# A change to a kernel

A Trainium2 kernel in raw Bass. Each change is traced through the code before it is run; then its result is given, and at the end why.

## The inputs

From the reference program:

~~~python
D_MODEL = 1024
BATCH = 1
SEQ = 256
DEPTH = 2
A_HEAD_DIM = 64
A_Q_HEADS = 8
A_KV_HEADS = 2
WINDOW = 128
ROPE_THETA = 10000.0
B_HEADS = 4
B_HEAD_DIM = 128
B_CONV = 4
B_CHUNK = 64
LRU_WIDTH = D_MODEL
LRU_BLOCKS = 4
LRU_CONV = 4
LRU_C = 8.0
D_FF = 4 * D_MODEL
A_Q_W = A_Q_HEADS * A_HEAD_DIM
A_KV_W = A_KV_HEADS * A_HEAD_DIM
B_W = B_HEADS * B_HEAD_DIM
HYB_SPLITS = (A_Q_W, A_KV_W, A_KV_W, 3 * B_W, B_W, B_HEADS, B_HEADS)
HYB_PROJ = A_Q_W + 2 * A_KV_W + 4 * B_W + 2 * B_HEADS
MIX_W = A_Q_W + B_W
N_HYB = (DEPTH + 1) // 2
N_REC = DEPTH // 2
DN_ALPHA = (2 * DEPTH) ** 0.25
DN_BETA = (8 * DEPTH) ** -0.25
LN_EPS = 1e-5
NORM_EPS = 1e-6
GRID_W = 64
CTX_LEN = 256
D_FF_2 = 4 * D_MODEL
N_MOD = 6
MLA_HEADS = 8
QK_NOPE = 64
QK_ROPE = 32
QK_DIM = QK_NOPE + QK_ROPE
V_DIM = 64
MLA_WIDTH = MLA_HEADS * V_DIM
Q_LORA = 256
KV_LORA = 128
AXIS_DIM = QK_ROPE // 2
Q_BLOCK = 128
SM_SCALE = 1.0 / math.sqrt(QK_DIM)
CONF_WIDTH = 256
CONF_K = 31
SC_WIDTH = 256
SC_K = 3
def setup_inputs(seed=0):
    out = dict(first_inputs(seed))
    for name, value in second_inputs(seed + 1).items():
        if name != "x":
            out[name + "_2"] = value
    return out
def setup_inputs(seed=0):
    import zlib
    import numpy as np
    out = dict(_drawn_inputs(seed))
    spreads = {}
    factors = {'hyb_sinks': 8.0,
     'hyb_a_log': 3.805,
     'hyb_norm_w': 8.0,
     'rec_conv_b': 3.165,
     'rec_b_a': 8.0,
     'rec_b_x': 8.0,
     'g_post_mix_2': 2.843,
     'g_post_mlp_2': 2.924,
     'g_q_2': 8.0,
     'g_kv_2': 3.548,
     'conf_dw_b_2': 7.486,
     'conf_ln_g_2': 4.164,
     'conf_ln_b_2': 8.0,
     'g_branch_2': 2.721}
    for name, (base, spread) in spreads.items():
        noise = np.random.default_rng([zlib.crc32(name.encode()), seed]).standard_normal(out[name].shape)
        drawn = base * np.exp(spread * noise) if base else spread * noise
        out[name] = __import__('jax').numpy.asarray(drawn.astype(out[name].dtype))
    for name, factor in factors.items():
        out[name] = (out[name] * factor).astype(out[name].dtype)
    return out
~~~

## The kernel

This version passes the check below. Parts that the changes do not touch are left out, as marked.

~~~python
import math
import numpy as np
import concourse.bass as bass
from concourse import mybir
F32 = mybir.dt.float32
F32R = mybir.dt.float32r
ALU = mybir.AluOpType
ACT = mybir.ActivationFunctionType
AX = mybir.AxisListType
P = 128
D = 1024
KT = D // P
SEQ = 256
CTX = 256
TB = SEQ + CTX
D_FF = 4096
DEPTH = 2
QUARTERS = D_FF // D
# ... lines 19 to 21 left out
A_DH = 64
# ... lines 23 to 27 left out
HEADS = 8
QK = 96
NOPE = 64
DV = 64
# ... lines 32 to 39 left out
BANKS = 4
HYB_IN = 22
GATES = 4
L2_IN = 14
# ... lines 44 to 90 left out
def _columns(widths):
    at, out = 0, {}
# ... lines 93 to 98 left out
def program(nc, xT_in, ctxT_in, weights, params_in, shared_in, hyb_in, out):
    psum = nc.alloc_psum_tensor("psum", [P, 8, 512], F32)
# ... lines 101 to 106 left out
    x_hi = nc.alloc_sbuf_tensor("x_hi", [P, KT, TB], F32R)
    x_lo = nc.alloc_sbuf_tensor("x_lo", [P, KT, TB], F32R)
    par = nc.alloc_sbuf_tensor("par", [P, N_PARAMS], F32)
    shared = nc.alloc_sbuf_tensor("shared", [P, N_SHARED], F32)
    ones = nc.alloc_sbuf_tensor("ones", [P, P], F32)
    eps = nc.alloc_sbuf_tensor("eps", [P, 2], F32)
    stat = nc.alloc_sbuf_tensor("stat", [P, TB], F32)
    rstd = nc.alloc_sbuf_tensor("rstd", [P, TB], F32)
# ... lines 115 to 118 left out
    mod_sums = nc.alloc_sbuf_tensor("mod_sums", [P, 2 * MOD_UNITS], F32)
    LAM_AT = (nc.sbuf_base + 31) // 32 * 32
    nc.alloc_sbuf_tensor("lam_place", [P, 6, KT], F32)
    SOFT_AT = (nc.sbuf_base + 31) // 32 * 32
    nc.alloc_sbuf_tensor("soft_place", [P, 4, 32], F32)
    Y0 = (nc.sbuf_base + 63) // 64 * 64
    Y_BYTES = KT * TB * 4
    M0 = Y0 + Y_BYTES
    END = nc.sbuf_usable_end
    class Region:
        def __init__(self, start, end):
            self.at, self.end = start, end
        def __call__(self, name, shape, dtype=F32):
            n = 4 * int(np.prod(shape[1:]))
            t = nc.alloc_sbuf_tensor_at(name, shape, dtype, offset=self.at)
            self.at += (n + 31) // 32 * 32
            assert self.at <= self.end, (name, self.at, self.end)
            return t
# ... lines 137 to 192 left out
    def sc(name, n=P):
        return shared[:, SCOL[name]:SCOL[name] + n]
    ident = sc("ident")
    def bc(ap, n):
        return ap.unsqueeze(1).broadcast_to([P, n, ap.shape[1]])
    def bank(b, n=512):
        return psum[:, b, 0:n]
    def cells(b, n, w):
        return psum[:, b:b + (n * w + 511) // 512, :].rearrange("p b c -> p (b c)")[:, 0:n * w].rearrange("p (n w) -> p n w", w=w)
# ... lines 202 to 207 left out
    consts_set, split_hi, x_ready = sem("consts_set"), sem("split_hi"), sem("x_ready")
    pe_step, act_step, dve_step = sem("pe_step"), sem("act_step"), sem("dve_step")
    flags = {}
    def flag(name):
        if name not in flags:
            flags[name] = sem(name)
        return flags[name]
    class Link:
        def __init__(self, engine, step):
            self.engine, self.step, self.count = engine, step, 0
        def __call__(self, instruction):
            instruction.then_inc(self.step, 1)
            self.count += 1
            self.engine.wait_ge(self.step, self.count)
    now = {"exp": False}
    def exp_set():
        if not now["exp"]:
            nc.scalar.preload_act_table_set("natural_log_exp_and_others")
            now["exp"] = True
# ... lines 227 to 233 stand in the diff
                                hi_ring[:, u % SPLIT_SLOTS, :].bitcast(F32), ALU.subtract).then_inc(lo_ready, 1)
    def next_lo(dve, u):
        if u + LEAD < UNITS and u + LEAD not in AFTER_MODS:
            lo_split(dve, u + LEAD)
    def first_los(dve, u):
        for v in range(u, u + LEAD):
            lo_split(dve, v)
    def unit(pe, u, hi, lo, T, first=None, n=None, turn=None):
# ... lines 242 to 247 left out
        for k in range(KT):
            if first:
                first(k)
# ... lines 251 to 255 left out
    def first_units(pe, u, hi, lo, T, first, n=None, turn=lambda u: u // BANKS, order=range(KT)):
        n = u if n is None else n
        pe.wait_ge(lo_ready, n + FIRST)
        for v in range(u, u + FIRST):
            pe.wait_ge(drained[v % BANKS], turn(v))
        for k in order:
            first(k)
            for v in range(u, u + FIRST):
                s = v % SPLIT_SLOTS
                w_hi, w_lo = hi_ring[:, s, k * P:(k + 1) * P], lo_ring[:, s, k * P:(k + 1) * P]
                nc.tensor.matmul(bank(v % BANKS, T), w_hi, hi[:, k, 0:T], start=(k == order[0]), stop=False)
                nc.tensor.matmul(bank(v % BANKS, T), w_hi, lo[:, k, 0:T], start=False, stop=False)
                last = nc.tensor.matmul(bank(v % BANKS, T), w_lo, hi[:, k, 0:T], start=False, stop=(k == order[-1]))
                if k == order[-1]:
                    last.then_inc(unit_done, 1)
# ... lines 271 to 295 left out
    def wait_unit(engine, u, n=None):
        engine.wait_ge(unit_done, (u if n is None else n) + 1)
    def wait_drained(engine, u, turn=None):
# ... lines 299 to 310 left out
    def mods(pe, place):
        for m in MOD_RANGE[place]:
            g, half = divmod(m, 2)
# ... lines 314 to 317 left out
            if half == 0 and i == 0 and b in SUMS_TAKEN[1:]:
                pe.wait_ge(flag("sums_taken"), SUMS_TAKEN.index(b))
# ... lines 320 to 329 left out
    def next_mods(dve, place):
        for b in batch_ends(place):
# ... lines 332 to 334 left out
            nc.vector.tensor_copy(mod_rows[:, :], psum[:, MODBANK, ROWS_AT:ROWS_AT + 2 * P]).then_inc(flag("rows_read"), 1)
    def next_mods_act(act, place):
        for b in batch_ends(place):
            act.wait_ge(mod_done, 2 * BATCH_AT[b + 1])
            act.wait_ge(flag("batch_turned"), b)
            nc.scalar.activation(mod_rows[:, :], psum[:, MODBANK, ROWS_AT:ROWS_AT + 2 * P], ACT.Copy).then_inc(flag("rows_read"), 1)
# ... lines 341 to 359 left out
    def hyb_pe(pe):
# ... lines 361 to 367 left out
        for u in range(HYB_IN):
            unit(pe, u, x_hi, x_lo, SEQ, first=(lambda k: pe.wait_ge(x_ready, k + 1)) if u == 0 else None)
            if u == 5:
                pe.wait_ge(hyb_loaded, 16)
                pe.wait_ge(flag("log_decay"), 1)
                nc.tensor.matmul(psum[:, 4, 16:24], hc("tri"), row(G_STEP), start=True, stop=True).then_inc(flag("cumsum"), 1)
# ... lines 374 to 511 left out
        first_units(pe, U_HOUT, x_hi, x_lo, SEQ, lambda k: pe.wait_ge(flag("merged"), 1 if k >= 4 else 2), order=LATE_FIRST)
# ... lines 513 to 515 left out
    def hyb_act(act, link):
# ... lines 517 to 521 left out
        for k in range(KT):
            nc.scalar.activation(x_hi[:, k, 0:SEQ], x[:, k, 0:SEQ], ACT.Copy).then_inc(split_hi, 1)
        exp_set()
        nc.scalar.activation(row(EXP_A, 0, 4), pcol("a_log", 0, 4), ACT.Exp).then_inc(flag("exp_abs"), 1)
        def silu(i):
# ... lines 527 to 529 left out
            if i < 8:
# ... lines 531 to 533 left out
                nc.scalar.activation(h_sq[:, i % 4, :], h_conv[:, i, :], ACT.Square).then_inc(flag("conv_squares"), 1)
# ... lines 535 to 544 left out
        for u in range(HYB_IN):
            wait_unit(act, u)
            if u < HYB_TILES:
                nc.scalar.activation(h_pad[:, u, B_TAPS - 1:], bank(u % BANKS, SEQ), ACT.Copy).then_inc(drained[u % BANKS], 1)
                if 1 <= u <= 4:
                    silu(u - 1)
            elif u < 17:
                nc.scalar.activation(h_qk[:, u - 12, :], bank(u % BANKS, SEQ), ACT.Copy).then_inc(drained[u % BANKS], 1)
            elif u == 17:
                nc.scalar.activation(h_vT[:, :], bank(u % BANKS, SEQ), ACT.Copy).then_inc(drained[u % BANKS], 1)
# ... lines 555 to 585 left out
        nc.scalar.activation(h_v[:, :, :], cells(0, 2, P), ACT.Copy).then_inc(flag("v_rows_read"), 1)
        act.wait_ge(flag("AT_ps"), 1)
        nc.scalar.activation(h_AT[:, :, :], cells(5, PAIRS, P), ACT.Copy).then_inc(flag("AT_ready"), 1)
        act.wait_ge(flag("qkT_ps"), 1)
        nc.scalar.activation(h_qkT[:, :, :], cells(3, PAIRS, P), ACT.Copy).then_inc(flag("qkT_ready"), 1)
        for level in range(1, len(DN_BLOCKS)):
            for dst, b, done, ready in ((h_Q, 0, "MT_ps", "MT_ready"), (h_TT, 5, "TT_ps", "TT_ready")):
                for part, half in enumerate(HALVES):
                    act.wait_ge(flag(done), 2 * level + part - 1)
                    nc.scalar.activation(dst[:, half[0]:half[-1] + 1, :], cells(b + part, PAIRS // 2, P), ACT.Copy).then_inc(flag(ready), 1)
        act.wait_ge(flag("u_ps"), 1)
        nc.scalar.activation(h_u[:, :, :], cells(0, PAIRS, P), ACT.Copy).then_inc(flag("u_ready"), 1)
        act.wait_ge(flag("S_ps"), 1)
        nc.scalar.activation(h_S[:, :, :], cells(3, 4, P), ACT.Copy).then_inc(flag("S_ready"), 1)
        act.wait_ge(flag("o_ps"), 1)
        nc.scalar.activation(h_sq[:, :, :], cells(5, 4, SEQ), ACT.Square).then_inc(flag("o_squares"), 1)
# ... lines 602 to 606 left out
        for f in range(2):
# ... lines 608 to 617 left out
            nc.scalar.activation(h_pT[:, :, :].rearrange("p t c -> p (t c)").rearrange("p (j c) -> p j c", c=P), cells(2, 12, P),
                                 ACT.Copy).then_inc(flag("a_pT_ready"), 1)
            if f == 0:
                act.wait_ge(flag("o_gated"), 1)
                nc.scalar.activation(x_hi[:, 4:8, 0:SEQ], h_o, ACT.Copy).then_inc(flag("merged_hi"), 1)
        act.wait_ge(flag("a_out_ps"), 2)
        nc.scalar.activation(x_hi[:, 0:4, 0:SEQ], cells(5, 4, SEQ), ACT.Copy).then_inc(flag("merged_hi"), 1)
    def hyb_dve(dve, link):
# ... lines 626 to 632 left out
        for k in range(KT):
            dve.wait_ge(split_hi, k + 1)
            nc.vector.tensor_tensor(x_lo[:, k, 0:SEQ], x[:, k, 0:SEQ], x_hi[:, k, 0:SEQ].bitcast(F32), ALU.subtract).then_inc(x_ready, 1)
# ... lines 636 to 757 left out
        for f in range(2):
# ... lines 759 to 769 left out
            if f:
                dve.wait_ge(flag("merged_hi"), 1)
                nc.vector.tensor_tensor(x_lo[:, 4:8, 0:SEQ], h_o, x_hi[:, 4:8, 0:SEQ].bitcast(F32), ALU.subtract).then_inc(flag("merged"), 1)
# ... lines 773 to 783 left out
        nc.vector.tensor_tensor(x_lo[:, 0:4, 0:SEQ], cells(5, 4, SEQ), x_hi[:, 0:4, 0:SEQ].bitcast(F32),
                                ALU.subtract).then_inc(flag("merged"), 1)
# ... lines 786 to 814 left out
    def norm_pe(pe, n, T, mean=None):
        if mean:
            for k in range(KT):
                wait_drained(pe, mean[1] + k)
# ... lines 819 to 827 left out
    def norm_rstd_act(act, link, n, T, e):
# ... lines 829 to 832 left out
        nc.scalar.activation(rstd[:, 0:T], stat[:, 0:T], ACT.Exp, scale=-0.5).then_inc(flag("norm_rstd"), 1)
    def squares_act(act, n, T, src, name, at, place=None):
        for k in range(KT):
            act.wait_ge(flag(name), at + k + 1)
            nc.scalar.activation(sq[:, k, 0:T], src[:, k, 0:T], ACT.Square).then_inc(flag("norm_sq"), 1)
# ... lines 838 to 844 left out
    def scaled_act(act, s, T, to, gain, bias, place=None):
        for c, (a, b) in enumerate(chunks(T)):
# ... lines 847 to 853 left out
            nc.scalar.activation(x_hi[:, a:b, 0:T], to[:, a:b, 0:T], ACT.Copy).then_inc(split_hi, b - a)
        if place:
            next_mods_act(act, place)
    def scaled_dve(dve, s, T, src, to):
        def lo(a, b):
            dve.wait_ge(split_hi, KT * (s + 1) + b)
            nc.vector.tensor_tensor(x_lo[:, a:b, 0:T], to[:, a:b, 0:T], x_hi[:, a:b, 0:T].bitcast(F32), ALU.subtract).then_inc(x_ready, b - a)
# ... lines 861 to 868 left out
    def split_dve(dve, s, k, T, src):
        dve.wait_ge(split_hi, KT * (s + 1) + k + 1)
        nc.vector.tensor_tensor(x_lo[:, k, 0:T], src[:, k, 0:T], x_hi[:, k, 0:T].bitcast(F32), ALU.subtract).then_inc(x_ready, 1)
    def split_act(act, s, T, src):
        for k in range(KT):
            act.wait_ge(flag("normed_f32"), KT * s + k + 1)
            nc.scalar.activation(x_hi[:, k, 0:T], src[:, k, 0:T], ACT.Copy).then_inc(split_hi, 1)
    def context_squares_act(act):
        act.wait_ge(ctx_loaded, 16)
        for k in range(KT):
            nc.scalar.activation(ctx_sq[:, k, CONTEXT], x[:, k, CONTEXT], ACT.Square).then_inc(flag("ctx_squares"), 1)
    def context_rstd_act(act, link):
# ... lines 881 to 884 left out
        nc.scalar.activation(rstd[:, CONTEXT], stat[:, CONTEXT], ACT.Exp, scale=-0.5).then_inc(flag("ctx_rstd"), 1)
    def context_scaled_act(act, link, blocks):
        for k in blocks:
# ... lines 888 to 890 left out
            nc.scalar.activation(x_hi[:, k, CONTEXT], y[:, k, CONTEXT], ACT.Copy).then_inc(flag("ctx_hi"), 1)
    def context_scaled_dve(dve, k):
        if k == 0:
            dve.wait_ge(flag("ctx_rstd"), 1)
        if k < KT:
            nc.vector.tensor_tensor(normed[:, k % 2, CONTEXT], x[:, k, CONTEXT], rstd[:, CONTEXT], ALU.mult).then_inc(flag("ctx_normed"), 1)
# ... lines 897 to 902 left out
    def modulated_act(act, s, T, l, part, place=None):
        scaled_act(act, s, T, y, lambda k, i: coef[:, l, part + 1, k, i:i + 1], lambda k, i: coef[:, l, part, k, i:i + 1], place)
    def layer_norm_dve(dve, link, n, ln, g, b, s, ahead):
        T = SEQ
# ... lines 907 to 933 left out
    def mlp_pe(pe, m, base, T, s):
        with pe.Fori(0, QUARTERS) as i:
            turn = lambda u: i * 4 + u // BANKS
            first_units(pe, base, x_hi, x_lo, T, lambda k: pe.wait_ge(x_ready, KT * (s + 1) + k + 1), i * 16 + base, turn)
            for u in range(base + FIRST, base + KT):
                unit(pe, u, x_hi, x_lo, T, n=i * 16 + u, turn=turn(u))
            for j in range(KT):
                u = base + KT + j
                unit(pe, u, hid_hi, hid_lo, T,
                     first=(lambda k: pe.wait_ge(flag("hidden_ready"), i * KT + (KT * QUARTERS * m + k + 1))) if j == 0 else None,
                     n=i * 16 + u, turn=turn(u))
    def mlp_act(act, link, m, base, T):
        for i in range(QUARTERS):
            for j in range(KT):
# ... lines 948 to 953 left out
                nc.scalar.activation(hid_hi[:, j, 0:T], relu[:, j % 2, 0:T], ACT.Square).then_inc(flag("hidden_hi"), 1)
            if m == 1 and i in (1, 2):
                context_scaled_act(act, link, range(4 * (i - 1), 4 * i))
    def mlp_dve(dve, link, m, base, T):
        for i in range(QUARTERS):
            first = base + 2 * KT * i
# ... lines 960 to 987 left out
    def rec_pe(pe, s):
        first_units(pe, U_REC, x_hi, x_lo, SEQ, lambda k: pe.wait_ge(x_ready, KT * (s + 1) + k + 1))
# ... lines 990 to 1016 left out
        first_units(pe, U_ROUT, x_hi, x_lo, SEQ, lambda k: pe.wait_ge(x_ready, KT * (s + 2) + k + 1))
        for u in range(U_ROUT + FIRST, U_ROUT + KT):
            unit(pe, u, x_hi, x_lo, SEQ)
    def rec_act(act, link, s):
# ... lines 1021 to 1024 left out
        for k in range(KT + 1):
            if k < KT:
                u = U_REC + k
                wait_unit(act, u)
                nc.scalar.activation(r_pad[:, k, B_TAPS - 1:], bank(u % BANKS, SEQ), ACT.Copy).then_inc(drained[u % BANKS], 1)
            if k:
                act.wait_ge(flag("r_conv"), k)
                nc.scalar.activation(r_hi[:, k - 1, :], r_x[:, k - 1, :], ACT.Copy).then_inc(flag("r_hi_ready"), 1)
# ... lines 1033 to 1066 left out
    def rec_dve(dve, link, s):
# ... lines 1068 to 1120 left out
        for k in range(KT):
# ... lines 1122 to 1125 left out
            next_lo(dve, u)
    PAD = CONF_K // 2
    r = Region(M0, END)
    c_conf = r("c_conf", [P, 2, TB])
    c_u_at = r.at
    c_u = r("c_u", [P, 2, 2, SEQ + 2 * PAD])
    c_sc = r("c_sc", [P, 2, TB])
    c_ch = r("c_ch", [P, 2, 2, SEQ + 2])
    c_b = r("c_b", [P, 2, TB])
    c_K = r("c_K", [P, HEADS, TB])
    c_Q_at = r.at
    c_Q = r("c_Q", [P, HEADS, TB])
    c_att_sq = Region(c_Q_at, END)("c_att_sq", [P, 4, TB])
    c_sq = Region(c_u_at, END)("c_sq", [P, 2, TB])
    r = Region(Y0, M0)
    c_kv = r("c_kv", [P, TB])
    c_kr = r("c_kr", [P, TB])
    c_q = r("c_q", [P, 2, TB])
    c_o = r("c_o", [P, 4, TB])
    r = Region(X0, X0 + 2 * KT * TB * 4)
    c_qh = r("c_qh", [P, 2, TB], F32R)
    c_ql = r("c_ql", [P, 2, TB], F32R)
# ... lines 1148 to 1163 stand in the diff
            self.base = U_L2 + l * L2_UNITS
            self.T = TB if l == 0 else SEQ
            self.S = self.T // SEQ
            self.split = 4 + 3 * l
            self.norm = 4 + 4 * l
# ... lines 1169 to 1176 stand in the diff
    def l2_pe(pe, L):
        l, T, S = L.l, L.T, L.S
        done = FIRST if l else EARLY
        if l:
            first_units(pe, L.base, x_hi, x_lo, T, lambda k: pe.wait_ge(x_ready, KT * (L.split + 1) + k + 1))
        else:
            lat_halves(pe, L.base, lambda k: pe.wait_ge(x_ready, KT * (L.split + 1) + k + 1))
        for j, name in enumerate(ORDER):
            if j >= done:
                unit(pe, L.base + j, x_hi, x_lo, L.width(name))
            if j == KV_SUM:
# ... lines 1188 to 1190 left out
                nc.tensor.matmul(bank(4, TB), ones[:, :], c_sq3[:, 0, :], start=True, stop=True).then_inc(flag("kvq_sum"), 1)
                wait_drained(pe, L.base + ORDER.index("kr"))
                nc.tensor.matmul(psum[0:QK, 6, 0:SEQ], sc("rot2")[0:QK, 0:QK], c_kr[0:QK, 0:SEQ], start=True,
                                 stop=True).then_inc(flag("kr_rot"), 1)
            if j == Q_SUM:
                pe.wait_ge(flag("kvq_sq"), 3 * l + 3)
                nc.tensor.matmul(bank(5, T), ones[:, :], c_sq3[:, 1, 0:T], start=True, stop=False)
                nc.tensor.matmul(bank(5, T), ones[:, :], c_sq3[:, 2, 0:T], start=False, stop=True).then_inc(flag("kvq_sum"), 1)
        for u in range(L.base + L2_IN - BANKS, L.base + L2_IN):
            wait_drained(pe, u)
        job = L.jobs * l
        def place(j):
            if j >= job + BANKS:
                pe.wait_ge(flag("job_read"), j - BANKS + 1)
            return psum[:, j % BANKS, :]
        u = L.base + L2_IN
# ... lines 1207 to 1209 left out
        for h in range(HEADS):
# ... lines 1211 to 1213 left out
            nc.tensor.matmul(o, w_hi, c_kl[:, :], start=False, stop=False)
            nc.tensor.matmul(o, w_lo, c_kh[:, :], start=False, stop=True).then_inc(flag("job_done"), 1)
        for t in range(4):
            o = place(job + HEADS + t)
            c = slice(t * P, (t + 1) * P)
            w_hi, w_lo = (ring[:, s, 512:1024] for ring in (hi_ring, lo_ring))
# ... lines 1220 to 1225 stand in the diff
            pe.wait_ge(lo_ready, u + 1)
            pe.wait_ge(flag("q_split"), 2 * l + 2)
            for h in range(4):
                o = place(job + HEADS + 4 + 4 * half + h)[0:QK, 0:T]
                for k in range(2):
                    c = (2 * h + k) * QK
                    w_hi, w_lo = hi_ring[:, s, c:c + QK], lo_ring[:, s, c:c + QK]
                    nc.tensor.matmul(o, w_hi, c_qh[:, k, 0:T], start=(k == 0), stop=False)
# ... lines 1234 to 1248 stand in the diff
            st, h = L.heads[i]
            first, n = keys(st)
            if i == 4:
                pe.wait_ge(flag("q_rotated"), 2 * l + 2)
            if i >= 2:
                pe.wait_ge(flag("p_exp"), 2 * (L.at + i - 1))
            for b in range(2):
                q = c_Q[0:QK, h, st * SEQ + b * P:st * SEQ + (b + 1) * P]
                last = nc.tensor.matmul(psum[:, 2 * (i % 2) + b, 0:n * P], q, c_K[0:QK, h, first * P:(first + n) * P], start=True, stop=True)
            last.then_inc(flag("s_ps"), 1)
        def turned(i):
            n = keys(L.heads[i][0])[1]
            if i:
                pe.wait_ge(flag("pT_ready"), L.at + i)
            pe.wait_ge(flag("p_ready"), L.at + i + 1)
            for k in range(n):
# ... lines 1265 to 1300 stand in the diff
                last.then_inc(flag("sc_sum"), 1)
# ... lines 1302 to 1324 stand in the diff
        l, T, S = L.l, L.T, L.S
        for j, name in enumerate(ORDER):
            u = L.base + j
            i = int(name[1]) if name[1] in "01" else 0
            if j in (KV_SUM + 1, Q_SUM + 1):
# ... lines 1330 to 1337 left out
                nc.scalar.activation(rstd[:, 0:W], stat[:, 0:W], ACT.Exp, scale=-0.5).then_inc(flag("kvq_rstd"), 1)
# ... lines 1339 to 1342 left out
            dst, f = {"g": (c_conf[:, i, 0:W], ACT.Sigmoid), "c": (c_sc[:, i, 0:W], ACT.Copy), "b": (c_b[:, i, 0:W], ACT.Copy),
                      "q": (c_q[:, i, 0:W], ACT.Copy), "k": ((c_kv if name == "kv" else c_kr)[:, 0:W], ACT.Copy)}[name[0]]
            if name in ("kv", "q0", "q1"):
                n = ("kv", "q0", "q1").index(name)
                nc.scalar.activation(c_sq3[:, n, 0:W], bank(u % BANKS, W), ACT.Square).then_inc(flag("kvq_sq"), 1)
# ... lines 1348 to 1350 left out
        wait_unit(act, L.base + L2_IN - 1)
        act.wait_ge(flag("kvq_normed"), 3 * l + 1)
        nc.scalar.activation(c_kh[:, :], c_kv[:, :], ACT.Copy).then_inc(flag("kvq_hi"), 1)
        for k in range(2):
            act.wait_ge(flag("kvq_normed"), 3 * l + 2 + k)
            nc.scalar.activation(c_qh[:, k, 0:T], c_q[:, k, 0:T], ACT.Copy).then_inc(flag("kvq_hi"), 1)
        for j in range(L.jobs):
            ends = (HEADS + 3, HEADS + 7, HEADS + 11)
            if j in ends:
                wait_unit(act, L.base + L2_IN + ends.index(j))
            else:
                act.wait_ge(flag("job_done"), (L.jobs - 3) * l + j + 1 - sum(j > e for e in ends))
            src = psum[:, j % BANKS, :]
            if j < HEADS:
                args = c_K[0:NOPE, j, :], src[0:NOPE, 0:TB]
            elif j < HEADS + 4:
                args = c_v[:, j - HEADS, :], src
            else:
                args = c_Q[0:QK, j - HEADS - 4, 0:T], src[0:QK, 0:T]
            nc.scalar.activation(*args, ACT.Copy).then_inc(flag("job_read"), 1)
        act.wait_ge(flag("job_read"), L.jobs * (l + 1))
        for i in range(3):
            act.sem_inc(drained[(L.base + L2_IN + i) % BANKS], 1)
        def exp(i):
            n = 4 if L.heads[i][0] == 0 else 2
            act.wait_ge(flag("s_max"), L.at + i + 1)
            if i >= 2:
                act.wait_ge(flag("pT_ps"), L.at + i - 1)
            for b in range(2):
                c = slice(2 * i + b, 2 * i + b + 1)
                exp_set()
# ... lines 1382 to 1401 stand in the diff
                exp_set()
                nc.scalar.activation(c_rstd[:, 0:T], c_stat[:, 0:T], ACT.Exp, scale=-0.5).then_inc(flag("sc_rstd"), 1)
            if step == "silu":
                for i in range(2):
                    act.wait_ge(flag("conf_scaled"), 2 * l + i + 1)
                    other_set()
# ... lines 1408 to 1442 stand in the diff
        for k in range(KT):
            u = L.base + L2_IN + 3 + k
            wait_unit(act, u)
            link(nc.scalar.activation(y[:, k, 0:T], bank(u % BANKS, T), ACT.Copy))
            nc.scalar.activation(sq[:, k, 0:T], bank(u % BANKS, T), ACT.Square).then_inc(flag("norm_sq"), 1)
            act.wait_ge(flag("norm_sq"), KT * (L.norm + 1) + k + 1)
            act.sem_inc(drained[u % BANKS], 1)
    def merged(k, T):
        return c_o[:, k, 0:T] if k < 4 else (c_conf[:, k - 4, 0:T] if k < 6 else c_sc[:, k - 6, 0:T])
    tap_done = []
    def l2_dve(dve, link, L):
        l, T, S = L.l, L.T, L.S
# ... lines 1455 to 1460 left out
        def split(ap):
            return ap.rearrange("p (s t) -> p s t", s=S)
        R = slice(NOPE, QK)
        cos2, sin2 = sc("cos2", SEQ)[R, :], sc("sin2", SEQ)[R, :]
        taps = []
        def conf_tap(i, j):
            acc, src = split(c_conf[:, i, 0:T]), c_u[:, i, 0:S, j:j + SEQ]
# ... lines 1468 to 1471 left out
        def sc_tap(i, j):
            acc, src = split(c_sc[:, i, 0:T]), c_ch[:, i, 0:S, j:j + SEQ]
# ... lines 1474 to 1478 left out
        def do_taps(n):
            for _ in range(min(n, len(taps))):
                f, i, j = taps.pop(0)
                other = next((q for q, t in enumerate(taps) if t[:2] != (f, i)), 0)
                if taps:
                    taps.insert(0, taps.pop(other))
                if (f, i) in tap_of:
                    dve.wait_ge(flag("taps"), tap_of[f, i])
                tap_done.append(0)
                tap_of[f, i] = len(tap_done)
                f(i, j).then_inc(flag("taps"), 1)
        for j, name in enumerate(ORDER):
            u = L.base + j
            i = int(name[1]) if name[1] in "01" else 0
            if name[0] in "ah":
                wait_drained(dve, u - 1)
                wait_unit(dve, u)
                src = split(bank(u % BANKS, T))
                if name[0] == "a":
                    nc.vector.tensor_tensor(c_u[:, i, 0:S, PAD:PAD + SEQ], src, split(c_conf[:, i, 0:T]),
                                            ALU.mult).then_inc(drained[u % BANKS], 1)
                    wait_drained(dve, u)
                    taps.extend((conf_tap, i, k) for k in range(CONF_K))
                else:
                    nc.vector.tensor_tensor(c_ch[:, i, 0:S, 1:1 + SEQ], src, split(c_sc[:, i, 0:T]),
                                            ALU.mult).then_inc(drained[u % BANKS], 1)
                    wait_drained(dve, u)
                    taps.extend((sc_tap, i, k) for k in range(SC_K))
            next_lo(dve, u)
            if j == KV_SUM + 2:
                dve.wait_ge(flag("kvq_rstd"), 2 * l + 1)
                wait_drained(dve, L.base + ORDER.index("kv"))
                nc.vector.scalar_tensor_tensor(c_kv[:, :], c_kv[:, :], pcol("g_kv", l), rstd[:, :], ALU.mult,
# ... lines 1512 to 1514 left out
                link(nc.vector.tensor_tensor(rot, psum[R, 6, 0:SEQ], sin2, ALU.mult))
                link(nc.vector.tensor_tensor(c_kr[R, 0:SEQ], c_kr[R, 0:SEQ], cos2, ALU.mult))
                link(nc.vector.tensor_tensor(c_kr[R, 0:SEQ], c_kr[R, 0:SEQ], rot, ALU.add))
                nc.vector.tensor_copy(c_K[R, :, :], c_kr[R, :].unsqueeze(1).broadcast_to([QK - NOPE, HEADS, TB])).then_inc(flag("K_ready"), 1)
            if j == Q_SUM + 3:
                dve.wait_ge(flag("kvq_rstd"), 2 * l + 2)
                wait_drained(dve, L.base + ORDER.index("q1"))
                for k in range(2):
# ... lines 1523 to 1529 stand in the diff
        nc.vector.tensor_tensor(c_kl[:, :], c_kv[:, :], c_kh[:, :].bitcast(F32), ALU.subtract).then_inc(flag("kv_split"), 1)
# ... lines 1531 to 1539 stand in the diff
            two = slice(2 * i, 2 * i + 2)
            link(nc.vector.tensor_reduce(c_soft[:, 0, two], psum[:, 2 * (i % 2):2 * (i % 2) + 2, 0:n * P], AX.X, ALU.max))
            nc.vector.tensor_scalar(c_soft[:, 1, two], c_soft[:, 0, two], -SM_SCALE, None, ALU.mult).then_inc(flag("s_max"), 1)
        def normalised(i):
            n = 4 if L.heads[i][0] == 0 else 2
            dve.wait_ge(flag("p_exp"), 2 * (L.at + i + 1))
            link(nc.vector.reciprocal(c_soft[:, 3, 2 * i:2 * i + 2], c_soft[:, 2, 2 * i:2 * i + 2]))
            for b in range(2):
                last = nc.vector.tensor_scalar(c_p[:, i % 2, b, 0:n * P], c_p[:, i % 2, b, 0:n * P],
                                               c_soft[:, 3, 2 * i + b:2 * i + b + 1], None, ALU.mult)
            last.then_inc(flag("p_ready"), 1)
# ... lines 1551 to 1560 stand in the diff
            if step == "center":
                dve.wait_ge(flag("conf_mean_ps"), l + 1)
                for i in range(2):
# ... lines 1564 to 1573 stand in the diff
                                                   ALU.mult, ALU.mult).then_inc(flag("branch_normed"), 1)
            if step == "last":
                dve.wait_ge(flag("branch_rstd"), 2 * l + 2)
                for i in range(2):
                    nc.vector.scalar_tensor_tensor(c_conf[:, i, 0:T], c_conf[:, i, 0:T], pcol("g_branch", KT * l + 4 + i), rstd[:, 0:T],
                                                   ALU.mult, ALU.mult).then_inc(flag("branch_normed"), 1)
        def rotate(g):
            dve.wait_ge(flag("q_rot"), 2 * l + g + 1)
            q = c_Q[R, 4 * g:4 * g + 4, 0:SEQ]
            turned = psum[R, 4 + 2 * g:6 + 2 * g, :].rearrange("p b c -> p (b c)").rearrange("p (h t) -> p h t", h=4)
            t = normed[R, :, :].rearrange("p a b -> p (a b)").rearrange("p (h t) -> p h t", h=4)
            four = lambda ap: ap.unsqueeze(1).broadcast_to([QK - NOPE, 4, SEQ])
            link(nc.vector.tensor_tensor(t, turned, four(sin2), ALU.mult))
# ... lines 1587 to 1610 stand in the diff
        dve.wait_ge(flag("attn_rstd"), l + 1)
        def attn_lo(k):
            dve.wait_ge(split_hi, KT * (L.split + 2) + 4 + k + 1)
            nc.vector.tensor_tensor(x_lo[:, k, 0:T], c_o[:, k, 0:T], x_hi[:, k, 0:T].bitcast(F32), ALU.subtract).then_inc(x_ready, 1)
        for k in range(4):
            nc.vector.scalar_tensor_tensor(c_o[:, k, 0:T], c_o[:, k, 0:T], pcol("g_branch", KT * l + k), rstd[:, 0:T], ALU.mult,
# ... lines 1617 to 1622 left out
        for k in range(KT):
            u = L.base + L2_IN + 3 + k
            wait_unit(dve, u)
            next_lo(dve, u)
    def coef_dve(dve, link, l):
        n = N_MOD * KT
        c = coef[:, l].rearrange("p m k s -> p (m k) s")
        sums = mod_sums[:, 2 * n * l:2 * n * (l + 1)].rearrange("p (m s) -> p m s", s=2)
        link(nc.vector.tensor_tensor(c, sums, pcol("b_mod", n * l, n).unsqueeze(2).broadcast_to([P, n, 2]), ALU.add))
# ... lines 1632 to 1638 left out
    with nc.Block() as block:
# ... lines 1640 to 1674 left out
        def _(act):
# ... lines 1676 to 1693 left out
            for L in LAYERS:
# ... lines 1695 to 1703 left out
                base = L.base + L2_IN + 3 + KT
                mlp_act(act, link, 2 + L.l, base, L.T)
                for k in range(KT):
                    wait_drained(act, base + MLP_UNITS - KT + k)
                    nc.scalar.activation(sq[:, k, 0:L.T], y[:, k, 0:L.T], ACT.Square).then_inc(flag("norm_sq"), 1)
                norm_rstd_act(act, link, L.norm + 3, L.T, 1)
        @block.vector
        def _(dve):
# ... lines 1712 to 1722 left out
            for L in LAYERS:
# ... lines 1724 to 1729 left out
                dve.wait_ge(x_ready, KT * (L.split + 4))
# ... lines 1731 to 1766 left out
def _weight_stream(i):
# ... lines 1768 to 1771 left out
    for t in range(4):
        heads = np.concatenate([w[:, t * A_DH:(t + 1) * A_DH], w[:, (t + 4) * A_DH:(t + 5) * A_DH]], axis=1)
# ... lines 1774 to 1784 left out
    for l in range(DEPTH):
        w = i["w_in_2"][l]
        conf, sc = 416, 928
# ... lines 1788 to 1798 left out
        for half in range(2):
# ... lines 1800 to 1813 left out
    both = lambda name: np.concatenate([_tiles(i[name][l]) for l in range(DEPTH)], axis=1)
# ... lines 1815 to 1833 left out
def _constants():
    f = np.float32
    a = np.arange(P)
    half = A_DH // 2
# ... lines 1838 to 1857 left out
    cos2, sin2, rot2 = np.ones((P, SEQ), f), np.zeros((P, SEQ), f), np.zeros((P, P), f)
# ... lines 1859 to 1887 left out
~~~

## The check

Each version is built for the chip and then run in the instruction-level simulator with its race detector on. The run must end, and the outputs must be finite and agree with the reference within bounds. A version can fail by a data race, a semaphore race, a deadlock, NaN or inf, wrong values, a read of memory that it has not written, or a refusal by the build. The simulator fills memory that was never written with NaN and refuses most reads of bytes that still belong to an earlier tile. The race detector takes semaphore waits and drains, with what follows from them, as order. Queue order serves between TensorE's matmuls and transposes, except in the row-tile case below; on another engine it does not order a compute instruction's write after an earlier compute instruction's read, whatever the distance. It also counts as data races, when nothing orders them, two engines on one PSUM bank and 32-partition quadrant, reads included; two matmuls from different row tiles of one tiling mode into one bank and quadrant; and two Pool instructions in which different Q7 cores both read or both write the same 16 partitions, the cores being counted from each operand's start partition. A wait on an engine's compute instruction covers its earlier compute instructions. Most reads of SBUF or PSUM bytes last written under another tensor's name are refused, padding included.

## Change 1, to the kernel above

~~~diff
--- before.py
+++ after.py
@@ -227,7 +227,7 @@
     def other_set():
         now["exp"] = False
     HYB_TILES = 12
-    LATE_FIRST = [4, 5, 6, 7, 0, 1, 2, 3]
+    LATE_FIRST = [6, 7, 4, 5, 0, 1, 2, 3]
     def lo_split(dve, u):
         dve.wait_ge(hi_ready, u + 1)
         nc.vector.tensor_tensor(lo_ring[:, u % SPLIT_SLOTS, :], raw_ring[:, UNIT_AT[u] % RAW_SLOTS, :],
@@ -1148,16 +1148,21 @@
     c_kh = r("c_kh", [P, TB], F32R)
     c_kl = r("c_kl", [P, TB], F32R)
     c_v = r("c_v", [P, 4, TB])
-    c_pT = r("c_pT", [P, 2, 2 * TB])
+    c_pT_low = r("c_pT_low", [P, 2, 2 * TB])
     c_stat = r("c_stat", [P, TB])
     c_rstd = r("c_rstd", [P, TB])
+    c_pT_high = Region(Y0, Y0 + 4 * TB * 4)("c_pT_high", [P, 2, 2 * TB])
+    def c_pT(i):
+        return (c_pT_low if i % 4 < 2 else c_pT_high)[:, i % 2, :]
     c_p = Region(X0, X0 + 4 * TB * 4)("c_p", [P, 2, 2, TB])
     c_soft = nc.alloc_sbuf_tensor_at("c_soft", [P, 4, 32], F32, offset=SOFT_AT)
     c_sq3 = Region(Y0 + 4 * TB * 4, M0)("c_sq3", [P, 3, TB])
     CONF_TAPS = [(i, j) for i in range(2) for j in range(CONF_K)]
     ORDER = ["g0", "a0", "g1", "a1", "kv", "kr", "q0", "q1", "c0", "h0", "c1", "h1", "b0", "b1"]
     KV_SUM, Q_SUM = 6, 9
-    STEPS = ["conf_mean", "center", "sums", "rstd", "silu", "again", "last"]
+    PE_STEPS = {0: ["mean"], 2: ["sums"], 3: ["sc"], 6: ["again"]}
+    ACT_STEPS = {2: ["squares"], 3: ["rstd"], 4: ["sc_rstd"], 5: ["silu"], 7: ["last"]}
+    DVE_STEPS = {1: ["center"], 4: ["scaled"], 5: ["sc"], 8: ["last"]}
     class Layer:
         def __init__(self, l):
             self.l = l
@@ -1169,8 +1174,6 @@
             self.updated = KT + 2 * KT * l
             self.heads = [(st, h) for st in range(self.S) for h in range(HEADS)]
             self.at = 0 if l == 0 else 2 * HEADS
-            self.hooks = dict(zip(range(8, 15) if l == 0 else range(2, 9), STEPS))
-            self.taps = 4 if l == 0 else 8
             self.jobs = 2 * HEADS + 4
         def width(self, name):
             return TB if name in ("kv", "kr") else self.T
@@ -1220,6 +1223,12 @@
             nc.tensor.matmul(o, c_kh[:, c], w_hi, start=True, stop=False)
             nc.tensor.matmul(o, c_kh[:, c], w_lo, start=False, stop=False)
             nc.tensor.matmul(o, c_kl[:, c], w_hi, start=False, stop=True).then_inc(unit_done if t == 3 else flag("job_done"), 1)
+        def rotations(g):
+            for h in range(4):
+                pe.wait_ge(flag("job_read"), L.jobs * (l + 1) - HEADS + 4 * g + h + 1)
+                last = nc.tensor.matmul(psum[0:QK, 4 + 2 * g + h // 2, (h % 2) * SEQ:(h % 2 + 1) * SEQ], sc("rot2")[0:QK, 0:QK],
+                                        c_Q[0:QK, 4 * g + h, 0:SEQ], start=True, stop=True)
+            last.then_inc(flag("q_rot"), 1)
         for half in range(2):
             u = L.base + L2_IN + 1 + half
             s = u % SPLIT_SLOTS
@@ -1234,15 +1243,11 @@
                     nc.tensor.matmul(o, w_hi, c_ql[:, k, 0:T], start=False, stop=False)
                     last = nc.tensor.matmul(o, w_lo, c_qh[:, k, 0:T], start=False, stop=(k == 1))
                 last.then_inc(unit_done if h == 3 else flag("job_done"), 1)
+                if half == 1 and h == 1:
+                    rotations(0)
         pe.wait_ge(flag("K_ready"), l + 1)
-        for g in range(2):
-            for h in range(4):
-                pe.wait_ge(flag("job_read"), L.jobs * (l + 1) - HEADS + 4 * g + h + 1)
-                last = nc.tensor.matmul(psum[0:QK, 4 + 2 * g + h // 2, (h % 2) * SEQ:(h % 2 + 1) * SEQ], sc("rot2")[0:QK, 0:QK],
-                                        c_Q[0:QK, 4 * g + h, 0:SEQ], start=True, stop=True)
-            last.then_inc(flag("q_rot"), 1)
+        rotations(1)
         pe.wait_ge(flag("q_rotated"), 2 * l + 1)
-        pe.wait_ge(flag("K_ready"), l + 1)
         def keys(st):
             return (0, 4) if st == 0 else (2, 2)
         def scores(i):
@@ -1265,36 +1270,35 @@
                 for b in range(2):
                     last = nc.tensor.transpose(cells(4, 8, P)[:, 2 * k + b, :], c_p[:, i % 2, b, k * P:(k + 1) * P], ident)
             last.then_inc(flag("pT_ps"), 1)
-        def out_of(i):
+        def out_pair(i):
             st, h = L.heads[i]
             first, n = keys(st)
             if i == 0:
                 pe.wait_ge(flag("q_rotated"), 2 * l + 2)
-            if i % 2 == 0 and i:
-                pe.wait_ge(flag("o_heads_read"), L.at // 2 + i // 2)
-            pe.wait_ge(flag("pT_ready"), L.at + i + 1)
-            r0 = (h % 2) * DV
-            o = psum[r0:r0 + DV, 6, 0:SEQ]
+            else:
+                pe.wait_ge(flag("o_heads_read"), (L.at + i) // 2)
+            pe.wait_ge(flag("pT_ready"), L.at + i + 2)
             for k in range(n):
-                last = nc.tensor.matmul(o, c_v[:, first + k, h * DV:(h + 1) * DV], c_pT[:, i % 2, k * SEQ:(k + 1) * SEQ],
-                                        start=(k == 0), stop=(k == n - 1))
-            last.then_inc(flag("o_head"), 1)
+                for m in range(2):
+                    last = nc.tensor.matmul(psum[m * DV:(m + 1) * DV, 6, 0:SEQ], c_v[:, first + k, (h + m) * DV:(h + m + 1) * DV],
+                                            c_pT(i + m)[:, k * SEQ:(k + 1) * SEQ], start=(k == 0), stop=(k == n - 1))
+            last.then_inc(flag("o_pair"), 1)
         def branch_pe(step):
-            if step == "conf_mean":
+            if step == "mean":
                 pe.wait_ge(flag("branches_done"), l + 1)
+                pe.wait_ge(flag("q_rotated"), 2 * l + 2)
                 for i in range(2):
                     last = nc.tensor.matmul(bank(7, T), ones[:, :], c_conf[:, i, 0:T], start=(i == 0), stop=(i == 1))
                 last.then_inc(flag("conf_mean_ps"), 1)
             if step in ("sums", "again"):
-                n = 3 * l + (1 if step == "sums" else 3)
                 if step == "again":
                     pe.wait_ge(flag("sc_rstd"), l + 1)
-                pe.wait_ge(flag("branch_sq"), n)
+                pe.wait_ge(flag("conf_sq"), 2 * l + (1 if step == "sums" else 2))
                 for i in range(2):
                     last = nc.tensor.matmul(bank(7, T), ones[:, :], c_sq[:, i, 0:T], start=(i == 0), stop=(i == 1))
                 last.then_inc(flag("branch_sum"), 1)
-            if step == "rstd":
-                pe.wait_ge(flag("branch_sq"), 3 * l + 2)
+            if step == "sc":
+                pe.wait_ge(flag("sc_sq"), l + 1)
                 pe.wait_ge(flag("branch_rstd"), 2 * l + 1)
                 for i in range(2):
                     last = nc.tensor.matmul(bank(7, T), ones[:, :], c_b[:, i, 0:T], start=(i == 0), stop=(i == 1))
@@ -1302,23 +1306,26 @@
         scores(0)
         scores(1)
         for i in range(len(L.heads)):
-            if i in L.hooks:
-                branch_pe(L.hooks[i])
             turned(i)
             if i + 2 < len(L.heads):
                 scores(i + 2)
-            if i:
-                out_of(i - 1)
-        out_of(len(L.heads) - 1)
-        if len(L.heads) in L.hooks:
-            branch_pe(L.hooks[len(L.heads)])
-        pe.wait_ge(flag("branch_rstd"), 2 * l + 2)
-        for i in range(4):
-            pe.wait_ge(flag("attn_sq"), 4 * l + i + 1)
-            last = nc.tensor.matmul(bank(7, T), ones[:, :], c_att_sq[:, i, 0:T], start=(i == 0), stop=(i == 3))
-        last.then_inc(flag("attn_sum"), 1)
+            if i and i % 2 == 0:
+                out_pair(i - 2)
+            for step in PE_STEPS.get(i, []):
+                branch_pe(step)
+        out_pair(len(L.heads) - 2)
+        def attn_sums():
+            pe.wait_ge(flag("branch_rstd"), 2 * l + 2)
+            for i in range(4):
+                pe.wait_ge(flag("attn_sq"), 4 * l + i + 1)
+                last = nc.tensor.matmul(bank(7, T), ones[:, :], c_att_sq[:, i, 0:T], start=(i == 0), stop=(i == 3))
+            last.then_inc(flag("attn_sum"), 1)
+        def block_of(k):
+            if k == LATE_FIRST[2]:
+                attn_sums()
+            pe.wait_ge(x_ready, KT * (L.split + 2) + LATE_FIRST.index(k) + 1)
         out = L.base + L2_IN + 3
-        first_units(pe, out, x_hi, x_lo, T, lambda k: pe.wait_ge(x_ready, KT * (L.split + 2) + LATE_FIRST.index(k) + 1), order=LATE_FIRST)
+        first_units(pe, out, x_hi, x_lo, T, block_of, order=LATE_FIRST)
         for u in range(out + FIRST, out + KT):
             unit(pe, u, x_hi, x_lo, T)
     def l2_act(act, link, L):
@@ -1382,20 +1389,20 @@
                 nc.scalar.activation(c_p[:, i % 2, b, 0:n * P], psum[:, 2 * (i % 2) + b, 0:n * P], ACT.Exp, bias=c_soft[:, 1, c],
                                      scale=SM_SCALE, accum_out=c_soft[:, 2, c]).then_inc(flag("p_exp"), 1)
         def branch_act(step):
-            if step == "center":
+            if step == "squares":
                 for i in range(2):
                     act.wait_ge(flag("conf_centered"), 2 * l + i + 1)
                     last = nc.scalar.activation(c_sq[:, i, 0:T], c_conf[:, i, 0:T], ACT.Square)
-                last.then_inc(flag("branch_sq"), 1)
+                last.then_inc(flag("conf_sq"), 1)
                 act.wait_ge(flag("sc_done"), l + 1)
-                nc.scalar.activation(c_b[:, :, 0:T], c_sc[:, :, 0:T], ACT.Square).then_inc(flag("branch_sq"), 1)
+                nc.scalar.activation(c_b[:, :, 0:T], c_sc[:, :, 0:T], ACT.Square).then_inc(flag("sc_sq"), 1)
             if step in ("rstd", "last"):
                 act.wait_ge(flag("branch_sum"), 2 * l + (1 if step == "rstd" else 2))
                 exp_set()
                 link(nc.scalar.activation(stat[:, 0:T], bank(7, T), ACT.Ln, bias=eps[:, 1:2], scale=1.0 / (2 * P)))
                 exp_set()
                 nc.scalar.activation(rstd[:, 0:T], stat[:, 0:T], ACT.Exp, scale=-0.5).then_inc(flag("branch_rstd"), 1)
-            if step == "rstd":
+            if step == "sc_rstd":
                 act.wait_ge(flag("sc_sum"), l + 1)
                 exp_set()
                 link(nc.scalar.activation(c_stat[:, 0:T], bank(7, T), ACT.Ln, bias=eps[:, 1:2], scale=1.0 / (2 * P)))
@@ -1408,35 +1415,40 @@
                     link(nc.scalar.activation(c_conf[:, i, 0:T], c_conf[:, i, 0:T], ACT.Silu, scale=pcol("conf_g", 2 * l + i),
                                               bias=pcol("conf_beta", 2 * l + i)))
                     last = nc.scalar.activation(c_sq[:, i, 0:T], c_conf[:, i, 0:T], ACT.Square)
-                last.then_inc(flag("branch_sq"), 1)
+                last.then_inc(flag("conf_sq"), 1)
         exp(0)
         exp(1)
         for i in range(len(L.heads)):
-            if i in L.hooks:
-                branch_act(L.hooks[i])
             n = 4 if L.heads[i][0] == 0 else 2
             act.wait_ge(flag("pT_ps"), L.at + i + 1)
-            if i >= 2:
-                act.wait_ge(flag("o_head"), L.at + i - 1)
-            nc.scalar.activation(c_pT[:, i % 2, 0:n * SEQ], cells(4, 8, P)[:, 0:2 * n, :].rearrange("p a b -> p (a b)"),
+            if i >= 4:
+                act.wait_ge(flag("o_pair"), (L.at + i - 4) // 2 + 1)
+            nc.scalar.activation(c_pT(i)[:, 0:n * SEQ], cells(4, 8, P)[:, 0:2 * n, :].rearrange("p a b -> p (a b)"),
                                  ACT.Copy).then_inc(flag("pT_ready"), 1)
+            for step in ACT_STEPS.get(i, []):
+                branch_act(step)
             if i + 2 < len(L.heads):
                 exp(i + 2)
-        if len(L.heads) in L.hooks:
-            branch_act(L.hooks[len(L.heads)])
-        for i in range(4):
+        def branch_hi(k):
+            nc.scalar.activation(x_hi[:, k, 0:T], merged(k, T), ACT.Copy).then_inc(split_hi, 1)
+        def attn_sq(i):
             act.wait_ge(flag("o_heads_read"), (L.at + len(L.heads)) // 2 - 3 + i)
             nc.scalar.activation(c_att_sq[:, i, 0:T], c_o[:, i, 0:T], ACT.Square).then_inc(flag("attn_sq"), 1)
-        act.wait_ge(flag("branch_normed"), 4 * (l + 1))
-        for k in LATE_FIRST[0:2]:
-            nc.scalar.activation(x_hi[:, k, 0:T], merged(k, T), ACT.Copy).then_inc(split_hi, 1)
+        for i in range(3):
+            attn_sq(i)
+        act.wait_ge(flag("o_pair"), (L.at + len(L.heads)) // 2)
+        act.wait_ge(flag("branch_normed"), 4 * l + 2)
+        branch_hi(LATE_FIRST[0])
+        attn_sq(3)
+        branch_hi(LATE_FIRST[1])
+        act.wait_ge(flag("branch_normed"), 4 * l + 4)
+        branch_hi(LATE_FIRST[2])
+        branch_hi(LATE_FIRST[3])
         act.wait_ge(flag("attn_sum"), l + 1)
         exp_set()
         link(nc.scalar.activation(stat[:, 0:T], bank(7, T), ACT.Ln, bias=eps[:, 1:2], scale=1.0 / (4 * P)))
         exp_set()
         nc.scalar.activation(rstd[:, 0:T], stat[:, 0:T], ACT.Exp, scale=-0.5).then_inc(flag("attn_rstd"), 1)
-        for k in LATE_FIRST[2:4]:
-            nc.scalar.activation(x_hi[:, k, 0:T], merged(k, T), ACT.Copy).then_inc(split_hi, 1)
         for i, k in enumerate(LATE_FIRST[4:]):
             act.wait_ge(flag("normed_f32"), KT * (L.split + 1) + i + 1)
             nc.scalar.activation(x_hi[:, k, 0:T], merged(k, T), ACT.Copy).then_inc(split_hi, 1)
@@ -1523,7 +1535,7 @@
                     nc.vector.scalar_tensor_tensor(c_q[:, k, 0:T], c_q[:, k, 0:T], pcol("g_q", 2 * l + k), rstd[:, 0:T], ALU.mult,
                                                    ALU.mult).then_inc(flag("kvq_normed"), 1)
             elif j < L2_IN - 1:
-                do_taps(4)
+                do_taps(4 if l else 5)
             if l == 0 and j == Q_SUM:
                 take_sums(dve, 1)
         dve.wait_ge(flag("kvq_hi"), 3 * l + 1)
@@ -1531,9 +1543,6 @@
         for k in range(2):
             dve.wait_ge(flag("kvq_hi"), 3 * l + 2 + k)
             nc.vector.tensor_tensor(c_ql[:, k, 0:T], c_q[:, k, 0:T], c_qh[:, k, 0:T].bitcast(F32), ALU.subtract).then_inc(flag("q_split"), 1)
-        for i in range(3):
-            next_lo(dve, L.base + L2_IN + i)
-            do_taps(6)
         def top(i):
             n = 4 if L.heads[i][0] == 0 else 2
             dve.wait_ge(flag("s_ps"), L.at + i + 1)
@@ -1551,10 +1560,10 @@
         def pair_out(i):
             if i >= 0 and i % 2:
                 st, h = L.heads[i]
-                dve.wait_ge(flag("o_head"), L.at + i + 1)
+                dve.wait_ge(flag("o_pair"), (L.at + i + 1) // 2)
                 nc.vector.tensor_copy(c_o[:, h // 2, st * SEQ:(st + 1) * SEQ], bank(6, SEQ)).then_inc(flag("o_heads_read"), 1)
         def branch_dve(step):
-            if step == "conf_mean":
+            if step == "taps":
                 do_taps(len(taps))
                 dve.wait_ge(flag("taps"), len(tap_done))
                 dve.sem_inc(flag("branches_done"), 1)
@@ -1564,10 +1573,11 @@
                     nc.vector.scalar_tensor_tensor(c_conf[:, i, 0:T], bank(7, T), -1.0 / (2 * P), c_conf[:, i, 0:T], ALU.mult,
                                                    ALU.add).then_inc(flag("conf_centered"), 1)
                 nc.vector.tensor_tensor(c_sc[:, :, 0:T], c_sc[:, :, 0:T], c_b[:, :, 0:T], ALU.mult).then_inc(flag("sc_done"), 1)
-            if step == "silu":
+            if step == "scaled":
                 dve.wait_ge(flag("branch_rstd"), 2 * l + 1)
                 for i in range(2):
                     nc.vector.tensor_tensor(c_conf[:, i, 0:T], c_conf[:, i, 0:T], rstd[:, 0:T], ALU.mult).then_inc(flag("conf_scaled"), 1)
+            if step == "sc":
                 dve.wait_ge(flag("sc_rstd"), l + 1)
                 for i in range(2):
                     nc.vector.scalar_tensor_tensor(c_sc[:, i, 0:T], c_sc[:, i, 0:T], pcol("g_branch", KT * l + 6 + i), c_rstd[:, 0:T],
@@ -1587,24 +1597,27 @@
             link(nc.vector.tensor_tensor(q, q, four(cos2), ALU.mult))
             link(nc.vector.tensor_tensor(q, q, t, ALU.add))
             dve.sem_inc(flag("q_rotated"), 1)
-        rotate(0)
+        for i in range(3):
+            next_lo(dve, L.base + L2_IN + i)
+            if i == 2:
+                rotate(0)
+                branch_dve("taps")
+            do_taps(6)
         top(0)
         top(1)
         normalised(0)
         rotate(1)
         for i in range(len(L.heads)):
-            if i in L.hooks:
-                branch_dve(L.hooks[i])
             if i + 1 < len(L.heads):
                 normalised(i + 1)
+            for step in DVE_STEPS.get(i, []):
+                branch_dve(step)
             if i + 2 < len(L.heads):
                 top(i + 2)
-            pair_out(i - 1)
-            do_taps(L.taps)
+            pair_out(i - 2)
         pair_out(len(L.heads) - 1)
-        if len(L.heads) in L.hooks:
-            branch_dve(L.hooks[len(L.heads)])
-        dve.wait_ge(flag("branch_normed"), 4 * (l + 1))
+        for step in DVE_STEPS.get(len(L.heads), []):
+            branch_dve(step)
         for i, k in enumerate(LATE_FIRST[:4]):
             dve.wait_ge(split_hi, KT * (L.split + 2) + i + 1)
             nc.vector.tensor_tensor(x_lo[:, k, 0:T], merged(k, T), x_hi[:, k, 0:T].bitcast(F32), ALU.subtract).then_inc(x_ready, 1)
~~~

### Trace

1. Hunks in order.
 - `LATE_FIRST` becomes [6,7,4,5,0,1,2,3].
 - `c_pT` splits into `c_pT_low` (old place) and `c_pT_high` at Y0, 8192 bytes. `STEPS` gives way to `PE_STEPS`, `ACT_STEPS`, `DVE_STEPS`; `L.hooks` and `L.taps` go.
 - `rotations(0)` (banks 4,5) moves into half 1, after h == 1; one duplicate `K_ready` wait goes.
 - `out_of` becomes `out_pair` (bank 6, `o_pair`).
 - `branch_sq` splits into `conf_sq` and `sc_sq`; the steps use bank 7.
 - `attn_sums` moves inside `first_units`.
 - ACT: steps follow the pT copy; the `x_hi` writes are reordered.
 - DVE: five taps per unit in layer 0, all taps finished early, `rotate(0)` earlier, `pair_out(i - 2)`.

2. `LATE_FIRST` in the first block: the wait is `flag("merged"), 1 if k >= 4 else 2`. The first four entries are still all at least 4, and `start=(k == order[0])` follows the list. Consistent.

3. Early rotation. Jobs number 20; q jobs are 12..19, and half 1 h 1 is job 17. `rotations(0)` waits `job_read` up to 20(l+1)-8+0+4, which is 16 in layer 0: jobs 0..15. Job 15 ends unit base+15, which PE has already issued, and ACT waits for it by `wait_unit`. No cycle. Jobs use banks 0..3, rotations(0) 4 and 5. The older readers of 4 and 5 are ACT's statistics; `kvq_rstd` leads through `kvq_normed`, `kvq_hi` and `q_split` to PE's `wait_ge(flag("q_split"), 2 * l + 2)`.

4. DVE now blocks in `rotate(0)` at i == 2. Could PE need a later DVE action to reach rotations(0)? All three `next_lo` calls precede it, as does `q_split`. ACT's job copies wait only on PE. DVE rotates c_Q heads 0..3 in place while ACT writes heads 4..7; PE's reads of 0..3 are covered by `q_rot`. rotations(1) writes banks 6,7 after `K_ready`, which covers the kr rotation's read of bank 6.

5. Does `c_pT_high` meet live data? The Y0 layout is c_kv 0..2047, c_kr 2048..4095, c_q 4096..8191, c_o from 8192. So it lies exactly over c_kv, c_kr, c_q. Its first write is ACT at i = 2, after `pT_ps` at+3. PE had by then passed `q_split`, `K_ready` and `q_rotated`, which cover DVE's last reads of c_q, c_kr and c_kv; ACT's own copies to c_qh and c_kh were waited through `kvq_hi`. Nothing printed reads the three afterwards in that layer. `y` overwrites the bytes only after `wait_unit` on an output unit, behind every out_pair in PE order.

6. pT slots: i = 0,1 low, 2,3 high, 4 low slot 0. ACT at i = 4 waits `o_pair` at/2+1, the pair of heads 0,1; i = 5 waits the same; i = 15 waits (0+11)//2+1 = 6, heads 10,11, whose slots i = 14,15 reuse. A high slot holds 1024 columns; n = 4 uses 1024.

7. `out_pair`: the m = 0 group writes partitions 0..63 of bank 6, m = 1 writes 64..127, interleaved over k. Is that two open groups clearing each other? The Trainium skill's PSUM page says first-matmul clearing covers the bank by the written quadrants, and that groups in different quadrants of one bank are independent. Both contract all 128 rows, so no two row tiles meet. The first pair waits `q_rotated` 2l+2 (bank 6 read by rotate(1)); pair 2 waits `o_heads_read` at/2+1. DVE gives that at i = 3 through `pair_out(1)`, on `o_pair` 1; PE issued that at i = 2. Last: out_pair(14) needs `o_heads_read` 7, given by pair_out(13) at DVE i = 15. No cycle.

8. Branch steps, first trips. PE i = 0 "mean" waits `branches_done` and `q_rotated` 2l+2, so bank 7 is clear of rotate(1); DVE gives both before its head loop. DVE i = 1 centres after normalised(2), whose exp(2) ran in ACT's i = 0. ACT i = 2 squares; PE i = 2 "sums" waits `conf_sq` 2l+1. ACT i = 3 "rstd"; PE i = 3 "sc" waits `sc_sq` and `branch_rstd` 2l+1, after scores(5), so DVE's top(5) is not held. ACT i = 4 "sc_rstd", DVE i = 4 "scaled", ACT i = 5 "silu" waits `conf_scaled`. PE i = 6 "again" waits `conf_sq` 2l+2 and `sc_rstd`. ACT i = 7 "last", DVE "last" at 8, in the loop for layer 0 and after it for layer 1. Each waits on work already issued.

9. Bank 7 and scratch reuse. Mean is read by DVE before `conf_centered`, which precedes sums; sums is read before `branch_rstd`; sc before `sc_rstd`; again before `branch_rstd` 2l+2, on which attn_sums waits. The second c_sq write follows PE's read through `branch_sum`. The second rstd write follows DVE's "scaled" through `conf_scaled`. c_sq over c_u is written after every tap, by `branches_done`.

10. Tail, `x_hi`. Taking X0 as the start of x_hi with x_lo after it, blocks 6,7 of x_hi lie over c_v; ACT waits the full `o_pair` first. It waits `branch_normed` 4l+2, and DVE step 5 does c_sc (blocks 6,7) before step 8 does c_conf, so the partial count names the right tensors. Blocks 4,5 wait 4l+4.

11. Tail, `x_lo`. DVE lost its `branch_normed` wait. x_lo 6,7 cover c_stat and c_rstd; 4,5 cover the low pT's slot 1. DVE's own read of c_rstd could race its write, as queue order does not serve. But `branch_normed` leads to ACT, then `split_hi`, which DVE awaits. The pT reads follow the same path by `o_pair`.

12. `attn_sums` at k = 4: PE first needs `x_ready` for 6 and 7. ACT issues both `split_hi` and attn_sq(3) before waiting on `attn_sum`, and DVE awaits only four `split_hi`, all before it. Bank 7 is apart from open banks 0..3. ACT's rstd overwrite follows `branch_normed` 4l+4, so "last" has read it. c_att_sq[i] overlays c_Q head i, whose final scores precede the awaited pair. No cycle.

13. Remaining places. `do_taps(5)` only draws more from a list whose chains wait by `tap_of`; after `do_taps(len(taps))` the last `do_taps(6)` is empty. `exp_set()` is still called before each Exp and Ln after silu.

14. No fault was found. The riskiest new access is ACT's write of `c_pT_high` over c_q; PE's `q_split` and `K_ready` waits followed by ACT's `pT_ps` wait close it. The omitted weight-split lines are untouched and their DVE calls keep their order. The forecast is that the version passes.

Verdict before the run: it passes the check (chance of passing: 86 in 100).

### Result

The version passed the check. It also gave the right result on a Trainium2 chip.

## Why change 1 passed

A near version failed with a data race:

~~~text
PsumBankConflict: PSUM bank conflict (core 0): PE WRITE(psum) and the earlier DVE READ(psum) both use PSUM bank 7, partitions 64-95, and nothing orders them: the earlier instruction is DVE instruction #928 and engine PE is only synchronized with DVE instructions through #927.
Prior Instruction I-5859 : DVE TensorTensor wait:S[q_rot]>=2 out=[dt.float32@normed_set+65536:[[1024, 32], [1, 1024]]] in=[dt.float32@psum_set+265216:[[4096, 32], [1, 1024]], dt.float32@shared_set+51456:[[796, 32], [0, 4], [1, 256]]] op=AluOpType.mult  update:S[dve_step]++1
[cut]
~~~

From that version to this one:

~~~diff
--- before.py
+++ after.py
@@ -1287,4 +1287,5 @@
             if step == "mean":
                 pe.wait_ge(flag("branches_done"), l + 1)
+                pe.wait_ge(flag("q_rotated"), 2 * l + 2)
                 for i in range(2):
                     last = nc.tensor.matmul(bank(7, T), ones[:, :], c_conf[:, i, 0:T], start=(i == 0), stop=(i == 1))
~~~

One place where this change can break is PSUM bank 7 at the new "mean" step. `rotations(1)` puts its products in banks 6 and 7, and DVE's `rotate(1)` reads them at `psum[R, 4 + 2 * g:6 + 2 * g, :]`. "mean" now runs at PE i = 0 and writes `bank(7, T)`.

`branches_done` does not cover that read: `branch_dve("taps")` raises it before `top(0)`, `normalised(0)` and `rotate(1)`. PE's `p_ready` wait in `turned(0)` reaches only `normalised(0)`, and `scores(2)` adds no `q_rotated` wait. So `pe.wait_ge(flag("q_rotated"), 2 * l + 2)` is the only printed line there that orders the write after the read.

The near version lacks exactly that line. Its message names a PE write against DVE instruction #928, a TensorTensor waiting `S[q_rot]>=2`, which is layer 0's `rotate(1)`; bank 7, partitions 64-95. PE was ordered only through #927, likely the end of `normalised(0)`.

In the kernel before the change, "conf_mean" came at i = 8 or i = 2, after `out_of(0)` had already waited for `q_rotated` 2l + 2.

The rule, in the check's description and the message, is that two engines may not use one bank and quadrant unordered. The Trainium skill's PSUM page says the hardware raises an error when two such accesses happen at the same time. The near version on a chip: not run.

The trace in hindsight. The forecast was right. Step 8 decided it: it named both waits of "mean" and said that `q_rotated` clears bank 7 of `rotate(1)`, the very line the near version lacks. Step 14 ranked `c_pT_high` as the riskiest access instead; no run tests that ranking. 

Step 10 took X0 as the start of x_hi, and step 11 built on it; that address is in left-out lines. Step 3's account of banks 4 and 5 rests partly on left-out statistics lines. The pass supports the orders claimed for `c_pT_high`, the paired outputs, the `x_lo` tail and `attn_sums` in the simulator; the right result on the chip was reported separately.

To carry over. When a step that writes a PSUM bank moves earlier in a loop, list the last readers of that bank and check that a wait at the new place covers each; a flag raised before such a read does not, and waits between the new place and the old one no longer help.
